# A change to a kernel

A Trainium2 kernel in Tile. Each change is traced through the code before it is run; then its result is given, and at the end why.

## The inputs

From the reference program:

~~~python
D_MODEL = 1024
BATCH = 1
SEQ = 512
DEPTH = 1
D_MIX = 2 * D_MODEL
D_ML = D_MIX // 2
N_ML_HEADS = 4
ML_HEAD_DIM = D_ML // N_ML_HEADS
QK_CONV = 4
ML_CHUNK = 128
D_CV = D_MIX - D_ML
CV_KERNEL = 31
N_IN = 2 * D_ML + D_ML + D_ML + 2 * N_ML_HEADS + 2 * D_CV
D_FF = ((8 * D_MODEL // 3 + 127) // 128) * 128
FFN_KERNEL = 3
N_MOD = 6
EPS = 1e-6
kernel_name = "hymba_style_mlstm_conformer_convffn_block"
_drawn_inputs = setup_inputs
def setup_inputs(seed: int = 0) -> dict:
    key = jax.random.key(seed)
    ks = jax.random.split(key, 24)
    def nrm(k, shape, scale):
        return jax.random.normal(k, shape, jnp.float32) * scale
    def gain(k, shape):
        return 1.0 + nrm(k, shape, 0.05)
    Ly = DEPTH
    fbias = jnp.linspace(3.0, 6.0, N_ML_HEADS, dtype=jnp.float32)[None, :] + nrm(ks[9], (Ly, N_ML_HEADS), 0.1)
    return {
        "x": nrm(ks[0], (BATCH, SEQ, D_MODEL), 1.0),
        "c": nrm(ks[1], (BATCH, D_MODEL), 1.0),
        "ada_w": nrm(ks[2], (Ly, D_MODEL, N_MOD * D_MODEL), 0.5 * D_MODEL ** -0.5),
        "ada_b": nrm(ks[3], (Ly, N_MOD * D_MODEL), 0.02),
        "mix_pre_g": gain(ks[4], (Ly, D_MODEL)),
        "mix_post_g": gain(ks[5], (Ly, D_MODEL)),
        "w_in": nrm(ks[6], (Ly, D_MODEL, N_IN), D_MODEL ** -0.5),
        "qk_conv_w": nrm(ks[7], (Ly, QK_CONV, 2 * D_ML), QK_CONV ** -0.5),
        "qk_conv_b": nrm(ks[8], (Ly, 2 * D_ML), 0.02),
        "igate_b": nrm(ks[10], (Ly, N_ML_HEADS), 0.1),
        "fgate_b": fbias,
        "ml_norm_g": gain(ks[11], (Ly, D_ML)),
        "cv_dw_w": nrm(ks[12], (Ly, CV_KERNEL, D_CV), CV_KERNEL ** -0.5),
        "cv_dw_b": nrm(ks[13], (Ly, D_CV), 0.02),
        "cv_ln_g": gain(ks[14], (Ly, D_CV)),
        "cv_ln_b": nrm(ks[15], (Ly, D_CV), 0.02),
        "w_out": nrm(ks[16], (Ly, D_MIX, D_MODEL), D_MIX ** -0.5),
        "ffn_pre_g": gain(ks[17], (Ly, D_MODEL)),
        "ffn_post_g": gain(ks[18], (Ly, D_MODEL)),
        "ffn_up": nrm(ks[19], (Ly, D_MODEL, 2 * D_FF), D_MODEL ** -0.5),
        "ffn_conv_w": nrm(ks[20], (Ly, FFN_KERNEL, 2 * D_FF), FFN_KERNEL ** -0.5),
        "ffn_conv_b": nrm(ks[21], (Ly, 2 * D_FF), 0.02),
        "ffn_down": nrm(ks[22], (Ly, D_FF, D_MODEL), D_FF ** -0.5),
    }
def setup_inputs(seed=0):
    import zlib
    import numpy as np
    out = dict(_drawn_inputs(seed))
    spreads = {}
    factors = {'mix_pre_g': 3.764,
     'mix_post_g': 3.507,
     'qk_conv_b': 64.0,
     'igate_b': 200.0,
     'ml_norm_g': 5.96,
     'cv_dw_b': 6.54,
     'cv_ln_g': 4.35,
     'cv_ln_b': 22.314,
     'ffn_pre_g': 3.004,
     'ffn_post_g': 3.99,
     'ffn_conv_b': 7.391}
    for name, (base, spread) in spreads.items():
        noise = np.random.default_rng([zlib.crc32(name.encode()), seed]).standard_normal(out[name].shape)
        drawn = base * np.exp(spread * noise) if base else spread * noise
        out[name] = __import__('jax').numpy.asarray(drawn.astype(out[name].dtype))
    for name, factor in factors.items():
        out[name] = (out[name] * factor).astype(out[name].dtype)
    return out
~~~

## The kernel

This version passes the check below. Parts that the changes do not touch are left out, as marked.

~~~python
from contextlib import ExitStack, contextmanager
import numpy as np
import concourse.bass as bass
import concourse.tile as tile
from concourse import mybir
from concourse._compat import with_exitstack
from concourse.masks import make_identity
F32 = mybir.dt.float32
F32R = mybir.dt.float32r
BF16 = mybir.dt.bfloat16
AF = mybir.ActivationFunctionType
ALU = mybir.AluOpType
PSUM = bass.MemoryType.PSUM
P = 128
D = 1024
T = 512
KT = D // P
NT = T // P
H = 4
DH = 256
DFF = 2816
NF = DFF // P
CK = 31
LATER = 100000
EPS = 1e-6
SLOTS = 44
ADAS = 2
SIDE = 5
CVS = 4
WSLOTS = 20
RAWS = 2
# ... lines 32 to 38 stand in the diff
    VEC[_name] = (_n, _n + _w)
    _n += _w
NVEC = _n
MIX = [*range(6), *range(8, 14), 6, 7, 14, 15]
@with_exitstack
def decoder_layer(ctx, tc, w_glu0, x, xT, c, adaT, vecs, w_glu, w_qko, w_v0, w_v, w_out, w_up, w_down, out):
    nc = tc.nc
    V, S, G, PE = nc.vector, nc.scalar, nc.gpsimd, nc.tensor
    const = ctx.enter_context(tc.tile_pool(name="const", bufs=1))
    slots = ctx.enter_context(tc.tile_pool(name="slots", bufs=SLOTS))
    wpool = ctx.enter_context(tc.tile_pool(name="wpool", bufs=WSLOTS))
    raws = ctx.enter_context(tc.tile_pool(name="raws", bufs=RAWS))
    upool = ctx.enter_context(tc.tile_pool(name="upool", bufs=1))
    dram = ctx.enter_context(tc.tile_pool(name="dram", bufs=1, space=bass.MemoryType.DRAM))
    adas = ctx.enter_context(tc.tile_pool(name="adas", bufs=ADAS))
    vpool = ctx.enter_context(tc.tile_pool(name="vpool", bufs=2))
    cvs = ctx.enter_context(tc.tile_pool(name="cvs", bufs=CVS))
    small = ctx.enter_context(tc.tile_pool(name="small", bufs=6))
    psum = ctx.enter_context(tc.tile_pool(name="psum", bufs=1, space=PSUM))
    @contextmanager
    def in_order():
        traced = nc.cur_bb.bb.instructions
        first = traced[-1]
        yield
        a = next(i for i in reversed(range(len(traced))) if traced[i] is first) + 1
        last = {}
        for ins in traced[a:]:
            if ins.engine in (V.engine, S.engine, G.engine):
                if ins.engine in last:
                    tc.add_manual_dep(ins, last[ins.engine].name, mybir.DependencyInfo(mybir.DependencyClass.NoSync, mybir.DependencyReason.DATA),
                                      reason="program order")
                last[ins.engine] = ins
    @contextmanager
    def given_order(table, heads_of):
        traced = nc.cur_bb.bb.instructions
        first = traced[-1]
        yield
        a = next(i for i in reversed(range(len(traced))) if traced[i] is first) + 1
        for eng, text in table.items():
            mine = [ins for ins in traced[a:] if ins.engine == eng.engine]
            runs = [[int(z) for z in t.split("-")] for t in text.split()]
            order = [k for r in runs for k in range(r[0], r[-1] + 1)]
            assert sorted(order) == list(range(len(mine)))
            for k, n in zip(order, order[1:]):
                tc.add_manual_dep(mine[n], mine[k].name, mybir.DependencyInfo(mybir.DependencyClass.NoSync, mybir.DependencyReason.DATA),
                                  reason="written order")
            if eng in heads_of:
                ahead = next(ins for ins in reversed(traced[:a]) if ins.engine == eng.engine)
                tc.add_manual_dep(mine[order[heads_of[eng]]], ahead.name, mybir.DependencyInfo(mybir.DependencyClass.NoSync, mybir.DependencyReason.DATA),
                                  reason="written order")
    def slot(name, dt=F32):
        return slots.tile([P, T], dt, tag="t", name=name)
    def mmbank(name):
        return psum.tile([P, T], F32, tag="mm", bufs=4, name=name)
    def atbank(name):
        return psum.tile([P, T], F32, tag="at", bufs=2, name=name)
    cspool = tc.tile_pool(name="cspool", bufs=1, space=PSUM)
    cps = cspool.__enter__().tile([P, D], F32, name="cps")
    cvpool = []
    def cvbank(name):
        return cvpool[0].tile([P, T], F32, tag="cv", name=name)
    ident = const.tile([P, P], F32, name="ident")
    make_identity(nc, ident)
    ones = const.tile([P, P], F32, name="ones")
    V.memset(ones, 1.0)
    tri = const.tile([P, P], F32, name="tri")
    G.affine_select(out=tri, in_=ones, pattern=[[1, P]], compare_op=ALU.is_ge, fill=0.0, base=0, channel_multiplier=-1)
    cmask = const.tile([P, P], F32, name="cmask")
    V.memset(cmask, 0.0)
    G.affine_select(out=cmask, in_=cmask, pattern=[[1, P]], compare_op=ALU.is_ge, fill=1e30, base=0, channel_multiplier=-1)
    zero = const.tile([P, 1], F32, name="zero")
    V.memset(zero, 0.0)
    mhalf = const.tile([P, NT], F32, name="mhalf")
    V.memset(mhalf, -0.5)
    vec = const.tile([P, NVEC], F32, name="vec")
    cb = const.tile([P, D], F32, name="cb")
# ... lines 115 to 121 stand in the diff
        a = VEC[name][0] + i
        return vec[:, a : a + 1]
    def vcols(name, i, n):
        a = VEC[name][0] + i
        return vec[:, a : a + n]
    for hf in range(2):
# ... lines 128 to 133 stand in the diff
        if i % 6 < 4 and 24 <= i < 40:
            r = spare[0][:, 2 * (i % 6) : 2 * (i % 6) + 2, :].rearrange("p j t -> p (j t)")
        else:
            r = adas.tile([P, D], F32, tag="ada", name=f"ada_{i}")
        nc.scalar.dma_start(r, adaT[i // 2][:, (i % 2) * D : (i % 2 + 1) * D])
        junk = small.tile([P, D], BF16, tag="junk", bufs=1, name=f"junk_{i}")
        t = V.scalar_tensor_tensor(out=junk, in0=r, scalar=1.0, in1=cb, op0=ALU.mult, op1=ALU.mult, accum_out=mod[:, i : i + 1])
        tc.add_manual_dep(t.ins, behind.ins.name, mybir.DependencyInfo(mybir.DependencyClass.NoSync, mybir.DependencyReason.DATA),
                          reason="order on VectorE")
    def ada_done(a, b):
        V.tensor_tensor(out=mod[:, a:b], in0=mod[:, a:b], in1=vcols("ada_b", a, b - a), op=ALU.add)
    def w_split(src, name, pool=None, tag="w", eng=None):
        n = src.shape[1]
        pool = pool or wpool
        hi = pool.tile([P, T], F32R, tag=tag, name=f"{name}h")
        lo = pool.tile([P, T], F32R, tag=tag, name=f"{name}l")
        S.activation(hi[:, :n], src, AF.Copy)
        (eng or G).tensor_tensor(out=lo[:, :n], in0=src, in1=hi[:, :n].bitcast(F32), op=ALU.subtract)
        return hi, lo
    def w_load(view, name, pool=None, tag="w"):
        n = view.shape[1]
        r = raws.tile([P, 2048], F32, tag="raw", name=name)
        nc.sync.dma_start(r[:, :n], view)
        return [w_split(r[:, a : min(a + T, n)], f"{name}_{a}", pool, tag) for a in range(0, n, T)]
    def blk(pieces, b):
        hi, lo = pieces[b // 4]
        a = (b % 4) * P
        return hi[:, a : a + P], lo[:, a : a + P]
    def mm3(ps, a, b, start, stop):
        PE.matmul(ps, a[0], b[0], start=start, stop=False)
        PE.matmul(ps, a[0], b[1], start=False, stop=False)
        PE.matmul(ps, a[1], b[0], start=False, stop=stop)
    def colsum(acc, n, name):
        ps = atbank(name)
        for i in range(n // P):
            PE.matmul(ps[:, i : i + 1], acc[:, i * P : (i + 1) * P], ones[:, :1], start=True, stop=True)
        return ps
    def bcast(col, n, name, bank=atbank):
        ps = bank(name)
        for i in range(n // P):
            PE.matmul(ps[:, i * P : (i + 1) * P], col[:, i : i + 1].to_broadcast([P, P]), ident, start=True, stop=True)
        return ps
    def rms_bcast(ps, n, scale, name, bank=atbank):
        m = n // P
        t = small.tile([P, NT], F32, tag="rt", name=f"{name}_t")
        V.tensor_scalar(out=t[:, :m], in0=ps[:, :m], scalar1=scale, scalar2=EPS, op0=ALU.mult, op1=ALU.add)
        r = small.tile([P, NT], F32, tag="rr", name=f"{name}_r")
        G.tensor_tensor(out=r[:, :m], in0=t[:, :m], in1=mhalf[:, :m], op=ALU.pow)
        return bcast(r, n, f"{name}_b", bank)
    def rms_factor(acc, n, scale, name):
        return rms_bcast(colsum(acc, n, f"{name}_s"), n, scale, name)
    RD = float(D) ** 0.5
    first = []
    def first_load(k):
        r = raws.tile([P, 2048], F32, tag="raw", name=f"ada{k}")
        for i in range(2):
            nc.sync.dma_start(r[:, i * D : (i + 1) * D], adaT[k][:, i * D : (i + 1) * D])
        first.append(r)
    first_load(0)
    nc.scalar.dma_start(vec[:, :FIRST], vecs[:, :FIRST])
    opening = in_order()
    opening.__enter__()
    xjunks = [slot(f"xjunk{hf}") for hf in range(2)]
    TURNED = KT // 2
    def x_turn(tt, xs):
        dg = slot(f"dg{tt}")[:, :P]
        V.tensor_scalar(out=dg, in0=ident, scalar1=xs[:, 1:], scalar2=None, op0=ALU.mult)
        for j in range(TURNED):
            PE.matmul(xT_ps[j][:, tt * P : (tt + 1) * P], xn[tt][j // NT][:, j % NT * P : (j % NT + 1) * P], dg, start=True, stop=True)
# ... lines 203 to 209 stand in the diff
                               accum_out=part[k][:, i : i + 1])
    xT_ps = [mmbank(f"xT{j}") for j in range(TURNED)]
    rb_ps = atbank("rb")
    last = None
    for tt in range(NT):
        if tt == 2:
            bp1 = const.tile([P, KT], F32, name="bp1")
            V.tensor_scalar(out=bp1, in0=vcols("ada_b", 0, 2 * KT).rearrange("p (j two) -> p j two", two=2)[:, :, 0], scalar1=1.0, scalar2=None,
                            op0=ALU.add)
            g32 = const.tile([P, KT], F32, name="g32")
            V.tensor_scalar(out=g32, in0=vcols("mix_pre_g", 0, KT), scalar1=RD, scalar2=None, op0=ALU.mult)
        xsq = small.tile([P, 2], F32, tag="adap", name=f"xsq{tt}")
        S.activation(xjunks[0], xn[tt][0], AF.Square, accum_out=xsq[:, :1])
        V.scalar_tensor_tensor(out=xjunks[1], in0=xn[tt][1], scalar=1.0, in1=xn[tt][1], op0=ALU.mult, op1=ALU.mult, accum_out=xsq[:, 1:])
        if tt == 1:
            S.activation(cb, cps, AF.Silu)
            cspool.__exit__(None, None, None)
# ... lines 227 to 236 stand in the diff
    xr = [slot(f"xr{j}") for j in range(KT)]
    def x_out(j, eng):
        if eng is S:
            S.activation(xr[j], xT_ps[j], AF.Copy)
        else:
            V.tensor_copy(xr[j], xT_ps[j])
    def u_tiles(name):
        hi = upool.tile([P, KT, T], F32R, tag="uh", name=f"{name}h")
        lo = upool.tile([P, KT, T], F32R, tag="ul", name=f"{name}l")
        return hi, lo, [(hi[:, j, :], lo[:, j, :]) for j in range(KT)]
    _, _, u = u_tiles("u")
    def make_u(j, src, n, gs, sh, rb, hi, lo, name):
        t = slots.tile([P, T], F32, tag="t", name=f"{name}t")[:, :n]
        V.scalar_tensor_tensor(out=t, in0=src, scalar=gs, in1=rb, op0=ALU.mult, op1=ALU.mult)
        S.activation(hi, t, AF.Identity, bias=sh)
        V.scalar_tensor_tensor(out=lo, in0=t, scalar=sh, in1=hi.bitcast(F32), op0=ALU.add, op1=ALU.subtract)
    glu_ps = {}
    G0 = 8
    glu_w = {}
    def glu_weights(i):
        glu_w[i] = w_load(w_glu[i], f"wglu{i}")
    banks0 = [mmbank(f"glu{i}") if i < 4 else atbank(f"glu{i}") if i < 6 else cvbank(f"glu{i}") for i in range(G0)]
    def passes(wk, k, which):
        for a, b in ((0, 0), (1, 0), (0, 1)):
            for i in which:
                PE.matmul(banks0[i], blk(wk, i)[a], u[k][b], start=k == 0 and a == b, stop=False)
    for k in range(KT):
        wk = {}
        r = adas.tile([P, D], F32, tag="ada", name=f"wglu0_{k}")
        nc.sync.dma_start(r, w_glu0[k])
        if k == 0:
            w_hi = wpool.tile([P, T], F32R, tag="w", name="wglu0_0_1h")
            S.activation(w_hi, r[:, T:], AF.Copy)
        if k + 1 < KT:
            first_load(k + 1)
        if k == 6:
            nc.sync.dma_start(vec[:, FIRST:], vecs[:, FIRST:])
        if 2 <= k <= TURNED + 1:
            j = TURNED + k - 2
# ... lines 276 to 282 stand in the diff
            w_lo = wpool.tile([P, T], F32R, tag="w", name="wglu0_0_1l")
            V.tensor_tensor(out=w_lo, in0=r[:, T:], in1=w_hi.bitcast(F32), op=ALU.subtract)
            wk[1] = w_hi, w_lo
            S.activation(hi, xT_ps[0], AF.Identity, scale=gs, bias=sh)
            S.activation(rb, rb_ps, AF.Copy)
            V.tensor_scalar(out=xr[0], in0=xT_ps[0], scalar1=gs, scalar2=sh, op0=ALU.mult, op1=ALU.add)
            V.tensor_tensor(out=lo, in0=xr[0], in1=hi.bitcast(F32), op=ALU.subtract)
            wk[0] = w_split(r[:, :T], "wglu0_0_0", eng=V)
            for j in range(1, TURNED):
                x_out(j, S)
            for i in range(2):
                ada_sum(1, i)
            passes(wk, k, (6, 7, 4, 5))
            passes(wk, k, range(4))
            continue
        if k >= TURNED:
            V.scalar_tensor_tensor(out=xr[k], in0=xr[k], scalar=gs, in1=rb, op0=ALU.mult, op1=ALU.mult)
        for b in range(2):
            wk[b] = w_split(r[:, b * T : (b + 1) * T], f"wglu0_{k}_{b}", eng=V)
        if k < TURNED:
            S.activation(hi, xr[k], AF.Identity, scale=gs, bias=sh)
            S.activation(xr[k], xr[k], AF.Identity, scale=gs, bias=sh)
        else:
            S.activation(hi, xr[k], AF.Identity, bias=sh)
        if k + 1 < KT:
            ada_sum(k + 1, 0)
        if k < TURNED:
            V.tensor_tensor(out=lo, in0=xr[k], in1=hi.bitcast(F32), op=ALU.subtract)
        else:
            last_u = V.scalar_tensor_tensor(out=lo, in0=xr[k], scalar=sh, in1=hi.bitcast(F32), op0=ALU.add, op1=ALU.subtract)
        if k + 1 < KT:
            ada_sum(k + 1, 1)
        if k < 4:
            passes(wk, k, range(G0))
        else:
            for i, ps in enumerate(banks0):
                mm3(ps, blk(wk, i), u[k], False, k == KT - 1)
    opening.__exit__(None, None, None)
    body = given_order({
        V: (
            "21 10 252 42 22 8-9 0-3 68 43-44 69 45 70 46 71 47 72 48 73 49 4 74 50 75 51 76 52 77 53 78 54 79 55 80 56 81 5 57 82 58 83 59 84 60 85 61 86 62 87 63 "
            "88 64 6 89 65 90 66 91 67 92-93 96-98 123 99 124 94-95 7 100 125 11 101 126 102 12 127 103 128 104 13 129 105 130 106 14 131 107 132 108 15 133 109 "
            "16-17 134 110 18 135 23 111 19 136 24 112 20 137 25 113 138 26 114 139 27 115 140 28 116 32 29 141 117 33 30 142 118 31 143 119 37 34 144 120 35 38 "
            "145 36 150 39 146 121-122 151 147 40 152-153 41 154-161 176 206 162 177 207 163 178 180 148-149 164 181 165 182 211-212 166 183 208 167 184 209 168 "
            "185 210 169 213 186 170 214 187 171 215 188 172 216 189 173 217 190 174 218 191-192 175 179 193 220 306 194 221 195 246 222 196 223 197 251 224 198 "
            "225 199 226 200 227 201 228 247-250 202 229 253 203 255 230 204 254 231 256-257 232 258 205 219 233-237 262 238 259 263 239 260 240 261 241-243 264 "
            "244 265-266 268-270 245 267 294 271 295 272 296 273-277 297 278 298 279 299 280-283 347 300 284-286 301-304 287-288 305 289-292 356-357 293 358 307 "
            "309 359 308 360 310-311 361 312 362-365 316 313 317 314-315 318-326 332-333 327 334-335 328-331 336-337 339-346 338 348-349 351 350 353 352 354-355 "
            "374 366 368 367 369-370 372 371 373 375 377 379 381 383 385 387 389 376 378 380 382 384 386 388 390-396 398 397 399-400 417 401-409 418-421 410-416 "
            "422 424 423 425-479 482-485 480 486-487 481 488-490 498-499 491-494 500 495 501 496-497 502-504 508-510 512 511 513 505-506 514-515 507 516-518 522 "
            "519-520 523 521 527 524 528 525 529 531 530 526 532-533 535 534 536 546-547 537-543 548 544 549-550 545 551-830 833 837 839 845 834 838 843 831 835 "
            "844 849 832 851 836 850 855 840 856 841-842 846-848 852-853 857 854 858-859 863 860 864 861 865 862 866-867 869 868 873-874 879 870 880 871-872 "
            "875-877 881 878 882-902"
        ),
        S: (
            "291 4 292 5-7 0 9-10 1 71-74 11 2-3 12 75 70 14 77-78 15 79 16-17 80 19-20 8 81 21-22 82 24-25 13 26-29 18 30-31 76 85 39 83 93 40 23 86-88 84 89-90 "
            "32-33 41 34 42-45 35-36 46 37-38 47 51 48-50 109 53 110 52 111-112 55 54 113-114 57 56 59 115 91 101 116 60 94-96 58 61 117 92 97 118 62 98 63-69 99 "
            "119 123 120-121 102-104 166 122 100 105 167 131 106 168-169 133 135-136 138-139 137 140 132 176-177 141 134 151-153 178 107 179 142-143 154 124-126 "
            "155-156 108 180 157 127-128 181 158-165 170-172 182 173 183 174 184 175 129 185 192 144-146 130 186 147 187-188 148 225 189 226 190 227 149 191 228 "
            "200 202-203 193-195 205-206 204 150 207 235 196 201 197 236 208 210-212 237 209 238 213-216 239-240 217-224 229 198 293 230 294 199 231 295 241 232 "
            "242 233 243 296 234 244 297-298 245 349 246-247 350 281 248 282 249 283 250 284 251 253-254 256-257 255 258 252 301-302 259 261-263 260 303-304 264 "
            "268-269 265-266 270 267 271 323-324 272-280 285-288 325 289 326 290 345 339 346-347 340 348 299-300 341 305-307 309 308 311 342 313 310 315 317 319 "
            "362 321 312 363 314 364 316 327 330 318 320 322 328 331 365 329 332-335 380 336-338 381-383 343-344 384 368-370 351 361 371 352 372 353 373-374 354 "
            "375 366 355 367 356 385 357 386-387 358 388 359 389 360 390-395 376-377 396 378 397 379 398-403 432-433 404-407 434-435 408-414 436-437 415-418 428 "
            "419 438-439 420-425 457-460 426-427 429-430 476-479 440 431 441-444 480-482 454 483 445 491-493 455 494 448 446-447 495-496 450 449 452 456 451 497 "
            "453 461 498 510-511 464-465 512 462 513 466 514-515 467 463 516 484 517 470 468-469 472 518 471 474 473 519 475 520 485 521-523 487 486 488 524 489 "
            "499 525 490 526 500 527-528 501 504 529 502-503 505-506 508 507 530 509 531-807 813 810 814 818 808 811 819 823 809 812 824 828 815 829 816-817 "
            "820-822 825-827 830-832 835 833 836 834 837-839 843-844 848 840 849 841-842 845-847 850-859"
        ),
        G: (
            "0-5 36 6 37 7 38 8 39 9 41 10-13 42 14-15 43 16-17 44 18-23 40 24 45-46 25 47-50 26-35 68-74 51 75 54 53 55 76 52 77 56 78 57 79 58 61 97 60 62 59 98 "
            "63 99 64 100-103 65 104 67 80 66 81 94 105 82 106 95 83 96 107-109 84 110 87 86 85 88 111-112 89 123 90 124-125 91 126 93 113-114 92 127 115 128 116 "
            "129-130 120-122 131-132 117 119 118 133-138 142-149 139-141 151-154 150 158-166 155-157 167-197 202-205 210-211 198-201 212-217 206-209 218-307"
        ),
    }, {V: 5, S: 1})
    body.__enter__()
    for i, ps in enumerate(banks0):
        glu_ps[i // 2, i % 2] = ps
# ... lines 361 to 364 left out
    def glu_gate(i):
        t = slot(f"gt{i}")
        S.activation(t, glu_ps[i, 1], AF.Tanh, scale=0.5)
        V.scalar_tensor_tensor(out=t, in0=t, scalar=1.0, in1=glu_ps[i, 0], op0=ALU.add, op1=ALU.mult)
# ... lines 369 to 381 left out
    cvw = const.tile([P, CK * KT], F32, name="cvw")
    behind(V.tensor_scalar(out=cvw, in0=vcols("cv_dw_w", 0, CK * KT), scalar1=0.5, scalar2=None, op0=ALU.mult), last_u)
    vs = [None] * H
    SPLIT = (H - 1,)
    gz = const.tile([P, NT, 2 * H], F32, name="gz")
    GB = 2 * H
    def make_v(h):
# ... lines 389 to 408 left out
        for tt, ps in enumerate(banks):
# ... lines 410 to 412 left out
            if h == 0:
                V.tensor_tensor(out=gz[:, tt, :], in0=ps[:, DH : DH + GB], in1=vcols("gate_b", 0, GB), op=ALU.add)
# ... lines 415 to 421 left out
        V.tensor_tensor(out=lo, in0=z, in1=hi.bitcast(F32), op=ALU.subtract)
        return hi, lo
    def conv4(ps, i, name):
        t = slot(f"{name}c")
        w = lambda tap: vcol("qk_conv_w", tap * 16 + i)
        S.activation(t, ps, AF.Identity, bias=vcol("qk_conv_b", i), scale=w(3))
        for d in range(1, 4):
            last_conv4[0] = V.scalar_tensor_tensor(out=t[:, d:], in0=ps[:, : T - d], scalar=w(3 - d), in1=t[:, d:], op0=ALU.mult, op1=ALU.add)
        S.activation(t, t, AF.Silu)
        return t
    ghalf = const.tile([P, KT], F32, name="ghalf")
    behind(V.tensor_scalar(out=ghalf, in0=vcols("ml_norm_g", 0, KT), scalar1=0.5, scalar2=None, op0=ALU.mult), last_u)
# ... lines 434 to 437 left out
    def head_load(h):
        pieces = []
        for part in range(3):
            pieces += w_load(w_qko[3 * h + part], f"wqko{h}_{part}")
# ... lines 442 to 458 left out
    def attention(h):
# ... lines 460 to 463 left out
        for cc in range(NT):
            n = NS[cc]
            sp = atbank(f"s{h}_{cc}")
            for d in range(2):
                if two:
                    mm3(sp[:, :n], [z[:, cc * P : (cc + 1) * P] for z in ks[d]], [z[:, cc * P :] for z in qs[d]], d == 0, d == 1)
                else:
                    PE.matmul(sp[:, :n], ks[d][:, cc * P : (cc + 1) * P], qs[d][:, cc * P :], start=d == 0, stop=d == 1)
            V.scalar_tensor_tensor(out=E[h][cc], in0=sp[:, :n], scalar=DH**-0.5, in1=E[h][cc], op0=ALU.mult, op1=ALU.mult)
# ... lines 473 to 479 left out
        for tt in range(NT):
            o = atbank(f"o{h}_{tt}")
            for cc in range(tt + 1):
                a = (tt - cc) * P
                if two:
                    (eh, el), (vh, vl) = [z[:, a : a + P] for z in E[h][cc]], vs[h][cc]
                    PE.matmul(o[:, : DH + 2], eh, vh, start=cc == 0, stop=False)
                    PE.matmul(o[:, :DH], eh, vl, start=False, stop=False)
                    PE.matmul(o[:, : DH + 2], el, vh, start=False, stop=cc == tt)
                else:
                    PE.matmul(o[:, : DH + 2], E[h][cc][:, a : a + P], vs[h][cc], start=cc == 0, stop=cc == tt)
# ... lines 491 to 498 left out
        V.tensor_tensor(out=dm, in0=dm, in1=em[:, :, h], op=ALU.max)
        G.tensor_tensor(out=dm, in0=dm, in1=dm, op=ALU.mult)
        G.tensor_tensor(out=ssq, in0=ssq, in1=dm, op=ALU.add)
        G.tensor_tensor(out=fac, in0=ssq, in1=mhalf, op=ALU.pow)
        for tt in range(NT):
            hv = hn[tt // 2][:, (tt % 2) * DH : (tt % 2 + 1) * DH]
            V.tensor_scalar(out=hv, in0=hv, scalar1=fac[:, tt : tt + 1], scalar2=None, op0=ALU.mult)
        yield
        for e in range(2):
            tp = atbank(f"hT{h}_{e}")
            for tt in range(NT):
                src = hn[tt // 2][:, (tt % 2) * DH + e * P : (tt % 2) * DH + (e + 1) * P]
                PE.transpose(tp[:, tt * P : (tt + 1) * P], src, ident)
            t = so[e]
            V.scalar_tensor_tensor(out=t, in0=t, scalar=1.0, in1=tp, op0=ALU.add, op1=ALU.mult)
# ... lines 514 to 516 left out
            last_lo[0] = V.scalar_tensor_tensor(out=lo, in0=t, scalar=g, in1=hi.bitcast(F32), op0=ALU.mult, op1=ALU.subtract)
# ... lines 518 to 520 left out
    def g16(name):
        return const.tile([P, NT, H], F32, name=name)
# ... lines 523 to 525 left out
    S.activation(fe, fa, AF.Exp, scale=-1.0)
    V.tensor_scalar(out=fu, in0=fe, scalar1=1.0, scalar2=None, op0=ALU.add)
    S.activation(fl, fu, AF.Ln)
    V.reciprocal(fr, fu)
    V.scalar_tensor_tensor(out=fa, in0=fu, scalar=-1.0, in1=fe, op0=ALU.add, op1=ALU.subtract)
    V.tensor_tensor(out=fr, in0=fr, in1=fa, op=ALU.mult)
    V.tensor_tensor(out=fl, in0=fl, in1=fr, op=ALU.subtract)
    V.scalar_tensor_tensor(out=lf, in0=fpre, scalar=0.0, in1=fl, op0=ALU.min, op1=ALU.subtract)
# ... lines 534 to 541 left out
    Ms = const.tile([P, T], F32R, name="Ms")
    V.memset(Ms.bitcast(F32), 0.0)
    rowsel = const.tile([P, H], F32R, name="rowsel")
    V.tensor_tensor(out=rowsel, in0=ident[:, :H], in1=ident[:, LOW : LOW + H], op=ALU.add)
    def make_E(h):
        mb = atbank(f"Mb{h}")
        PE.matmul(mb, rowsel[:, h : h + 1].to_broadcast([P, P]), Ms, start=True, stop=True)
        md = slot(f"Md{h}")
        V.tensor_tensor(out=md.rearrange("p (t m) -> p t m", t=NT), in0=mb.rearrange("p (t m) -> p t m", t=NT),
                        in1=cmask[:, None, :].to_broadcast([P, NT, P]), op=ALU.add)
# ... lines 552 to 563 left out
    for d in range(NT):
        PE.matmul(fps[:, d * H : NT * H], ones if d else tri, lf[:, : NT - d, :].rearrange("p t h -> p (t h)"), start=d == 0, stop=d == NT - 1)
    Fc, ga = g16("Fc"), g16("ga")
    V.tensor_copy(Fc, fv)
    V.tensor_tensor(out=ga, in0=gz[:, :, :H], in1=Fc, op=ALU.subtract)
    head_proj(0, 3)
    aps = atbank("aT")
    for tt in range(NT):
        PE.matmul(aps[:H, tt * P : (tt + 1) * P], ga[:, tt, :], ident, start=True, stop=True)
    Mr = slot("Mr")[:H, :]
    V.tensor_tensor_scan(out=Mr, data0=aps[:H, :], data1=zero[:H, :].to_broadcast([H, T]), initial=0.0, op0=ALU.max, op1=ALU.max)
    S.activation(Ms[:H, :], Mr, AF.Copy)
    V.tensor_tensor(out=Ms[LOW : LOW + H, :], in0=Mr, in1=Ms[:H, :].bitcast(F32), op=ALU.subtract)
# ... lines 577 to 579 left out
    for tt in range(NT):
        PE.matmul(mv[:, tt, :], Mr[:, tt * P : (tt + 1) * P], ident[:H, :H], start=True, stop=True)
    em = g16("em")
    V.tensor_tensor(out=em, in0=Fc, in1=mv, op=ALU.add)
    S.activation(em, em, AF.Exp, scale=-1.0)
    V.tensor_scalar(out=em, in0=em, scalar1=EPS**0.5, scalar2=None, op0=ALU.mult)
    head_proj(0, 5)
    make_E(0)
    RD = float(D) ** 0.5
    gains = const.tile([P, 4 * KT], F32, name="gains")
    rows_d = [dram.tile([D], F32, tag=f"row{i}", name=f"row_d{i}") for i in range(4)]
    def send_rows(a, n, queue=nc.scalar):
        ps = mmbank(f"gT{a}") if a == KT else atbank(f"gT{a}")
        PE.transpose(ps[:n, :P], gains[:, a : a + n], ident)
# ... lines 594 to 597 left out
    def row(i, make, name, queue=nc.scalar):
        rows = make(name) if make is not cvtile else [make(f"{name}r{hf}") for hf in range(2)]
        for hf, r in enumerate(rows):
            queue.dma_start(r, rows_d[i][hf * T : (hf + 1) * T].partition_broadcast(P))
        return rows
    def gain(i, first, g):
        V.scalar_tensor_tensor(out=gains[:, i * KT : (i + 1) * KT], in0=mod[:, first : first + KT], scalar=RD, in1=vcols(g, 0, KT),
                               op0=ALU.mult, op1=ALU.mult)
    x1_d = [[dram.tile([P, T], F32, tag=f"x1d{tt}_{hf}", name=f"x1d{tt}_{hf}") for hf in range(2)] for tt in range(NT)]
# ... lines 607 to 610 left out
        S.activation(junk, src, AF.Square, accum_out=col)
    def token_factor(sq, name):
        t = small.tile([P, 1], F32, tag="tt", name=f"{name}t")
        V.tensor_scalar(out=t, in0=sq[:, :1], scalar1=sq[:, 1:2], scalar2=D * EPS, op0=ALU.add, op1=ALU.add)
# ... lines 615 to 621 left out
    msq = const.tile([P, 2 * NT], F32, name="msq")
    def wo_rows(hf, g):
        return w_load(w_out[hf, g], f"wo{hf}_{g}")
# ... lines 625 to 629 left out
        for tt, ps in enumerate(mixa):
            mm3(ps, (hy[k][0][:, tok(tt)], hy[k][1][:, tok(tt)]), wo[0][n % 4], n == 0, n == 2 * KT - 1)
    ys = [None] * KT
    ysum = const.tile([P, T], F32, name="ysum")
    ysq = const.tile([P, T], F32, name="ysq")
    last_tap = [None]
    def cv_block(j, behind=None):
        tc.cur_priority += LATER
        cp = cvbank(f"cv{j}")
        w = lambda tap: cvw[:, tap * KT + j : tap * KT + j + 1]
        S.activation(cp, cvx[j], AF.Identity, bias=vcol("cv_dw_b", j), scale=w(CK - 1))
# ... lines 641 to 650 left out
        for d in range(SIDE + 1, CK):
            last_tap[0] = V.scalar_tensor_tensor(out=cp[:, d:], in0=cvx[j][:, : T - d], scalar=w(CK - 1 - d), in1=cp[:, d:], op0=ALU.mult, op1=ALU.add)
# ... lines 653 to 661 left out
        if j:
            mean_of = ys[0] if j == 1 else ysum
            dl = cvtile(f"ydl{j}")
            V.scalar_tensor_tensor(out=dl, in0=mean_of, scalar=-1.0 / j, in1=y, op0=ALU.mult, op1=ALU.add)
# ... lines 666 to 673 left out
    def norm_mean():
        tot = cvbank("ytot")
        PE.matmul(tot, ones, ysum, start=True, stop=True)
        dm = cvtile("ydm")
        V.scalar_tensor_tensor(out=dm, in0=tot, scalar=-1.0 / P, in1=ysum, op0=ALU.mult, op1=ALU.add)
        S.activation(dm, dm, AF.Square, scale=KT**-0.5)
        V.tensor_tensor(out=ysq, in0=ysq, in1=dm, op=ALU.add)
        for j in range(KT):
            V.scalar_tensor_tensor(out=ys[j], in0=tot, scalar=-1.0 / D, in1=ys[j], op0=ALU.mult, op1=ALU.add)
# ... lines 683 to 685 left out
    def norm_rows():
        yb = rms_bcast(yr[0], T, 1.0 / D, "ry", cvbank)
        for j in range(KT):
            V.tensor_tensor(out=ys[j], in0=ys[j], in1=yb, op=ALU.mult)
            S.activation(ys[j], ys[j], AF.Silu, bias=vcol("cv_ln_b", j), scale=vcol("cv_ln_g", j))
# ... lines 691 to 729 left out
    gain(0, 16, "mix_post_g")
# ... lines 731 to 758 left out
    x1 = [[slot(f"x1_{tt}_{hf}") for hf in range(2)] for tt in range(NT)]
    wide1 = vpool.tile([P, 2 * T + 8], F32, tag="vh", name="g1r")
    g1r = row(0, lambda n: [wide1[:, :T], wide1[:, T : 2 * T]], "g1")
    for tt in range(NT):
        for hf in range(2):
            nc.scalar.dma_start(x1[tt][hf], x[tok(tt), hf * T : (hf + 1) * T])
    for tt, ps in enumerate(mixa):
        V.tensor_tensor(out=mg[tt], in0=ps, in1=g1r[0], op=ALU.mult)
        sq_sum(ps, msq[:, 2 * tt : 2 * tt + 1], f"mixa{tt}")
    banks = [atbank(f"mixb{tt}") if tt < 2 else cvbank(f"mixb{tt}") for tt in range(NT)]
# ... lines 769 to 771 left out
        for tt, ps in enumerate(banks):
            mm3(ps, (hy[k][0][:, tok(tt)], hy[k][1][:, tok(tt)]), wo[n_ % 4], n_ == 0, False)
    V.scalar_tensor_tensor(out=gains[:, KT : 2 * KT], in0=sc2[:, :, 0], scalar=1.0, in1=vcols("ffn_pre_g", 0, KT), op0=ALU.add, op1=ALU.mult)
    V.tensor_scalar(out=gains[:, KT : 2 * KT], in0=gains[:, KT : 2 * KT], scalar1=RD, scalar2=None, op0=ALU.mult)
# ... lines 776 to 781 left out
    def chain_sums(tt):
        ps = banks[tt]
        sq_sum(ps, msq[:, 2 * tt + 1 : 2 * tt + 2], f"mixb{tt}")
        un = adas.tile([P, D], F32, tag="ada", name=f"un{tt}")
        uns[tt] = [un[:, :T], un[:, T:]]
        V.tensor_tensor(out=uns[tt][1], in0=ps, in1=g1r[1], op=ALU.mult)
        return token_factor(msq[:, 2 * tt : 2 * tt + 2], f"rm{tt}")
    def chain_x(tt, r):
        xsq = small.tile([P, 2], F32, tag="xsq", name=f"xsq{tt}")
        for hf, m in enumerate((mg[tt], uns[tt][1])):
            V.scalar_tensor_tensor(out=x1[tt][hf], in0=m, scalar=r, in1=x1[tt][hf], op0=ALU.mult, op1=ALU.add)
            sq_sum(x1[tt][hf], xsq[:, hf : hf + 1], f"x1_{tt}_{hf}")
        for hf, un in enumerate(uns[tt]):
            V.tensor_tensor(out=un, in0=x1[tt][hf], in1=gs2r[hf], op=ALU.mult)
        return token_factor(xsq, f"rf{tt}")
    def chain_u(tt, r):
        for hf, un in enumerate(uns[tt]):
            V.scalar_tensor_tensor(out=un, in0=un, scalar=r, in1=sh2r[hf], op0=ALU.mult, op1=ALU.add)
    turned = {}
    def turn_tile(tt):
        turned[tt] = [atbank(f"xT{tt}_{hf}") for hf in range(2)]
        for tp, un in zip(turned[tt], uns[tt]):
            for i in range(NT):
                PE.transpose(tp[:, i * P : (i + 1) * P], un[:, i * P : (i + 1) * P], ident)
    def turn_out(tt):
        for hf, tp in enumerate(turned[tt]):
            js = slice(NT * hf, NT * (hf + 1))
            part = tp.rearrange("p (j t) -> p j t", j=NT)
            hi, lo = (z[:, tt // 2, js, (tt % 2) * P : (tt % 2 + 1) * P] for z in (u2h, u2l))
            S.activation(hi, part, AF.Copy)
            last_lo[0] = V.tensor_tensor(out=lo, in0=part, in1=hi.bitcast(F32), op=ALU.subtract)
# ... lines 813 to 839 left out
    with in_order():
        for tt in range(3):
# ... lines 842 to 870 left out
        early.append([cvbank(f"up2_{half}") for half in range(2)])
# ... lines 872 to 881 left out
    for tt in range(NT):
        for hf in range(2):
            nc.scalar.dma_start(x1_d[tt][hf], x1[tt][hf])
    def halves(z):
        return z.rearrange("p (h t) -> p h t", h=2)
    def conv3(ps, i, name):
        t = cvtile(f"{name}c")
        w = lambda tap: vcol("ffn_conv_w", tap * 44 + i)
        S.activation(t, ps, AF.Identity, bias=vcol("ffn_conv_b", i), scale=w(2))
        for d in range(1, 3):
            V.scalar_tensor_tensor(out=t[:, d:], in0=ps[:, : T - d], scalar=w(2 - d), in1=t[:, d:], op0=ALU.mult, op1=ALU.add)
# ... lines 893 to 910 left out
        V.tensor_tensor(out=s1, in0=a21, in1=a22, op=ALU.add)
        V.tensor_tensor(out=a21, in0=a11, in1=a21, op=ALU.subtract)
        V.tensor_tensor(out=s2, in0=s1, in1=a11, op=ALU.subtract)
        V.tensor_tensor(out=s4, in0=a12, in1=s2, op=ALU.subtract)
# ... lines 915 to 941 left out
        V.tensor_tensor(out=b22, in0=b22, in1=b12, op=ALU.subtract)
        V.tensor_tensor(out=b12, in0=b12, in1=b11, op=ALU.subtract)
        V.tensor_tensor(out=b11, in0=b22, in1=b11, op=ALU.add)
        V.tensor_tensor(out=b21, in0=b21, in1=b11, op=ALU.subtract)
# ... lines 946 to 960 left out
        S.activation(lo, src, AF.Copy, scale=-1.0)
        G.dma_start(lo, src, accum_op=ALU.add)
        return hi, lo
    def form_product(ps, w, b, start, stop):
        for k in range(NT):
            a = tuple(z[:, k * P : (k + 1) * P] for z in w)
            for n, (x, y) in enumerate(((a[0], b[k][0]), (a[0], b[k][1]), (a[1], b[k][0]))):
                PE.matmul(ps, x, y, start=start and k == 0 and n == 0, stop=stop and k == NT - 1 and n == 2, skip_group_check=True)
# ... lines 969 to 981 left out
        V.tensor_tensor(out=u2, in0=X[:, :HT], in1=p15[:, :HT], op=ALU.add)
        V.tensor_tensor(out=Z[:, :HT], in0=Z[:, :HT], in1=u2, op=ALU.add)
        V.tensor_tensor(out=X[:, HT:], in0=X[:, HT:], in1=u2, op=ALU.add)
        V.tensor_tensor(out=Z[:, HT:], in0=Z[:, :HT], in1=p15[:, HT:], op=ALU.add)
# ... lines 986 to 993 left out
    def plain_unit(i):
# ... lines 995 to 1002 left out
        bank = cvbank if i == SUNITS[0] - 1 else mmbank
        return [plain_half(bank(f"up{i}_{half}"), pieces, half * KT) for half in range(2)]
    def unit_out(i, a, g, F):
        S.activation(g, g, AF.Silu)
        V.tensor_tensor(out=F[:, (i % 2) * T : (i % 2 + 1) * T], in0=a, in1=g, op=ALU.mult)
    def ada_fetch(i):
        r = adas.tile([P, D], F32, tag="ada", name=f"ada_{i}")
        nc.scalar.dma_start(r, adaT[i // 2][:, (i % 2) * D : (i % 2 + 1) * D])
        return r
    def ada_add(i, r):
        junk = small.tile([P, D], BF16, tag="junk", bufs=1, name=f"junk_{i}")
        V.scalar_tensor_tensor(out=junk, in0=r, scalar=1.0, in1=cb, op0=ALU.mult, op1=ALU.mult, accum_out=mod[:, i : i + 1])
# ... lines 1015 to 1045 left out
        V.tensor_tensor(out=t3, in0=b22, in1=b12, op=ALU.subtract)
        V.tensor_tensor(out=b12, in0=b12, in1=b11, op=ALU.subtract)
        V.tensor_tensor(out=b22, in0=b22, in1=b12, op=ALU.subtract)
# ... lines 1049 to 1066 left out
    fsq = const.tile([P, 2 * NT], F32, name="fsq")
    def load_g2(m):
        nc.sync.dma_start(kept[:, m % 5, :], g2_d[ORDER[m]])
    def part(form, q):
# ... lines 1071 to 1073 left out
    def prod1(m, which):
        (a11, s3), (s1, s2) = (halves_of(z) for z in (pairs[ORDER[m]] if m < NM - SPILLED else again[ORDER[m]]))
        ps, form, w = {"p1": (p1, a11, "b1"), "p5": (p5, s1, "t1"), "p7": (p7, s3, "t3"), "p6": (p6, s2, "t2")}[which]
        for q in range(2):
            mm3(ps[q], part(form, q), w1[m][w], m == 0, m == NM - 1)
# ... lines 1079 to 1093 left out
        behind_turn(V.tensor_tensor(out=r[2], in0=r[0], in1=r[2], op=ALU.subtract))
# ... lines 1095 to 1124 left out
    with in_order():
# ... lines 1126 to 1128 left out
        V.tensor_tensor(out=a11, in0=a11, in1=a21, op=ALU.subtract)
        V.tensor_tensor(out=a21, in0=a21, in1=a22, op=ALU.add)
# ... lines 1131 to 1133 left out
        V.tensor_tensor(out=a11, in0=a22, in1=a11, op=ALU.subtract)
# ... lines 1135 to 1138 left out
        before = i - 1, conv3(pa, i - 1, f"fa{i - 1}"), pg
        for m in range(MS, NM):
# ... lines 1141 to 1146 left out
            pa = plain_half(cvbank(f"up{j}_0"), value, 0)
# ... lines 1148 to 1172 left out
            if m == NM - 2:
                send_rows(3 * KT, KT)
                early_raw = adas.tile([P, D], F32, tag="ada", name="wd1_0")
                load1(0, [slot("wd1_0t"), early_raw[:, :T], early_raw[:, T:], slot("wd1_0b")])
            if m == NM - 1:
                wide = adas.tile([P, D], F32, tag="ada", name="g2r")
# ... lines 1179 to 1202 left out
            pg = plain_half(cvbank(f"up{j}_1"), gate, 0)
# ... lines 1204 to 1212 left out
            if m == MS + 4:
                ada_done(40, 48)
                gain(3, 40, "ffn_post_g")
# ... lines 1216 to 1223 left out
        p6 = [cvbank(f"p6_{q}") for q in range(2)]
# ... lines 1225 to 1290 left out
    def prod2(m, which, q):
        a12, a22, s4 = g2[m]
        ps, form, w = {"p2": (p1, a12, "b2"), "p3": (p5, s4, "b4"), "p4": (p7, a22, "t4")}[which]
        a, b = part(form, q), w2[m][w]
        for i, (x, y) in enumerate(((a[0], b[0]), (a[0], b[1]), (a[1], b[0]))):
            PE.matmul(ps[q], x, y, start=False, stop=m == NM - 1 and i == 2, skip_group_check=True)
    for q in range(2):
        sq_sum(sp5[q], fsq[:, 2 * (2 + q) + 1 : 2 * (2 + q) + 2], f"c22_{q}")
    for q in range(2):
        V.tensor_tensor(out=sp5[q], in0=sp5[q], in1=g2r[1], op=ALU.mult)
    xrs = []
    for m in range(NM):
# ... lines 1303 to 1305 left out
        if m > 1:
            forms2(m)
            w2[m] = parts2(m) if m < M2 else parts2(m, 2, 3) | parts2(m, 0, 2)
        for tt in {1: (0, 1), 2: (2,), 3: (3,)}.get(m, ()):
            xrs.append([cvtile(f"xr{tt}_{hf}") if tt < 2 else slot(f"xr{tt}_{hf}") for hf in range(2)])
            for hf in range(2):
                nc.sync.dma_start(xrs[tt][hf], x1_d[tt][hf])
        if m + 3 < NM:
            load2(m + 3)
        if m + 5 < NM:
            load_g2(m + 5)
        if 0 < m < M2:
            for which in ("p2", "p3", "p4"):
                for n in (0, 1) if m == 1 else (m,):
                    for q in range(2):
                        prod2(n, which, q)
    def last_products(tt):
        for which in ("p2", "p3") if tt < 2 else ("p4",):
            for m in range(M2, NM):
                prod2(m, which, tt % 2)
    def last(tt, hf):
        if tt >= 2:
            return p7[tt % 2] if hf == 0 else sp5[tt % 2]
        return (p5 if hf else p1)[tt]
    def last_square(tt, hf):
        sq_sum(last(tt, hf), fsq[:, 2 * tt + hf : 2 * tt + hf + 1], f"dn{tt}_{hf}")
    scaled = {(2 + q, 1): sp5[q] for q in range(2)}
    def last_scale(tt, hf):
        scaled[tt, hf] = m = slot(f"fo{tt}_{hf}")
        V.tensor_tensor(out=m, in0=last(tt, hf), in1=g2r[hf], op=ALU.mult)
    def last_factor(tt):
        return token_factor(fsq[:, 2 * tt : 2 * tt + 2], f"ro{tt}")
    def last_out(tt, r, hf):
        m = scaled[tt, hf]
        V.scalar_tensor_tensor(out=m, in0=m, scalar=r, in1=xrs[tt][hf], op0=ALU.mult, op1=ALU.add)
        (nc.scalar if hf and tt == 1 else nc.sync).dma_start(out[tok(tt), hf * T : (hf + 1) * T], m)
    with in_order():
        last_products(2)
        last_products(3)
        last_square(2, 0)
        r2 = last_factor(2)
        last_scale(2, 0)
        last_out(2, r2, 1)
        last_out(2, r2, 0)
        last_products(0)
        last_square(3, 0)
        r3 = last_factor(3)
        last_scale(3, 0)
        last_out(3, r3, 1)
        last_out(3, r3, 0)
        last_square(0, 0)
        last_scale(0, 0)
        last_products(1)
        last_square(0, 1)
        r0 = last_factor(0)
        last_scale(0, 1)
        last_out(0, r0, 0)
        last_out(0, r0, 1)
        last_square(1, 0)
        last_scale(1, 0)
        last_square(1, 1)
        r1 = last_factor(1)
        last_scale(1, 1)
        last_out(1, r1, 0)
        last_out(1, r1, 1)
    body.__exit__(None, None, None)
def _layout(i):
    f = lambda n: np.asarray(i[n])
    c_ = np.ascontiguousarray
    w_in = f("w_in")[0]
    def cols(w, n0):
        return w[:, n0 : n0 + P].reshape(-1, P, P).transpose(1, 0, 2)
    def tiles(w, starts, per):
        blocks = [cols(w, s).reshape(P, -1) for s in starts]
        return c_(np.stack([np.concatenate(blocks[a : a + per], 1) for a in range(0, len(blocks), per)]))
    vec = lambda v: v.reshape(-1, P).T
    taps = lambda w: np.concatenate([vec(r) for r in w], 1)
    gate_b = np.concatenate([f("igate_b")[0], f("fgate_b")[0]])
# ... lines 1384 to 1391 stand in the diff
    vw = lambda w: c_(w.reshape(2, 4, P, -1).transpose(0, 2, 1, 3).reshape(2, P, -1))
    parts = [vecs[n] if n in vecs else vec(f(n)[0]) for n in VEC]
    qko = [(base + h * DH + e * P) for h in range(H) for base in (0, D, 3 * D) for e in range(2)]
    a0 = 4 * D + 2 * H
    wo = f("w_out")[0]
    return {
        "w_glu0": c_(np.stack([cols(w_in, a0 + b * D + j * P) for j in range(4) for b in range(2)]).transpose(2, 1, 0, 3).reshape(KT, P, 8 * P)),
        "x": c_(f("x")[0]),
        "xT": c_(f("x")[0].T.reshape(KT, P, T)[KT // 2 :]),
        "c": c_(f("c")[0]),
        "adaT": c_(adaT.reshape(24, 2, P, D).transpose(0, 2, 1, 3).reshape(24, P, 2 * D)),
        "vecs": c_(np.concatenate(parts, 1)),
        "w_glu": tiles(w_in, [a0 + b * D + j * P for j in range(KT) for b in range(2)], 2),
        "w_qko": tiles(w_in, qko, 2),
        "w_v0": vw(np.concatenate([w_in[:, 2 * D : 2 * D + DH], w_in[:, 4 * D : a0]], 1)),
        "w_v": c_(np.stack([vw(w_in[:, 2 * D + h * DH : 2 * D + (h + 1) * DH]) for h in range(1, H)])),
        "w_out": c_(wo.reshape(2 * KT, P, 2, T)[MIX].reshape(4, NT, P, 2, T).transpose(3, 0, 2, 1, 4).reshape(2, 4, P, 4 * T)),
        "w_up": tiles(f("ffn_up")[0], [b * DFF + j * P for j in range(NF) for b in range(2)], 2),
        "w_down": c_(f("ffn_down")[0].reshape(NF // 2, 2, P, 2, T).transpose(0, 2, 1, 3, 4).reshape(NF // 2, P, 4, T)[:, :, [2, 0, 1, 3]]
                     .reshape(NF // 2, P, 2 * D)),
    }
def kernel(**inputs):
    import concourse.bacc as bacc
    from concourse.bass_utils import run_bass_kernel_spmd
    nc = bacc.Bacc("TRN2", target_bir_lowering=False, num_devices=1, dynamic_dma_scratch_size=1024)
    arrays, args = {}, []
    for name, a in _layout(inputs).items():
        arrays[f"in_{name}"] = a
        args.append(nc.dram_tensor(f"in_{name}", a.shape, mybir.dt.from_np(a.dtype), kind="ExternalInput").ap())
    out = nc.dram_tensor("out", (T, D), F32, kind="ExternalOutput").ap()
    with tile.TileContext(nc, schedule_with_timeline_sim=True) as tc:
        with tc.manual_schedule(engines={mybir.EngineType.SP, mybir.EngineType.PE}):
            decoder_layer(tc, *args, out)
    r = run_bass_kernel_spmd(nc, [arrays], core_ids=[0])
    got = r.results[0]["out"]
    return got.reshape(1, T, D)
~~~

## The check

Each version is built for the chip and then run in the instruction-level simulator with its race detector on. The run must end, and the outputs must be finite and agree with the reference within bounds. A version can fail by a data race, a semaphore race, a deadlock, NaN or inf, wrong values, a read of memory that it has not written, or a refusal by the build. The simulator fills memory that was never written with NaN and refuses most reads of bytes that still belong to an earlier tile. Tile gives a tile its slot at its first write; tiles of one tag take their slots in the order in which the code first writes them, while other ready work may be reordered; a deadlock over slots is found when the kernel is built. The race detector takes semaphore waits and drains, with what follows from them, as order. Queue order serves between TensorE's matmuls and transposes, except in the row-tile case below; on another engine it does not order a compute instruction's write after an earlier compute instruction's read, whatever the distance. It also counts as data races, when nothing orders them, two engines on one PSUM bank and 32-partition quadrant, reads included; two matmuls from different row tiles of one tiling mode into one bank and quadrant; and two Pool instructions in which different Q7 cores both read or both write the same 16 partitions, the cores being counted from each operand's start partition. A wait on an engine's compute instruction covers its earlier compute instructions. Most reads of SBUF or PSUM bytes last written under another tensor's name are refused, padding included.

## Change 1, to the kernel above

~~~diff
--- before.py
+++ after.py
@@ -32,7 +32,7 @@
 VEC = {}
 _n = 0
 for _name, _w in [
-    ("ada_b", 48), ("mix_pre_g", 8), ("mix_post_g", 8), ("ffn_pre_g", 8), ("ffn_post_g", 8),
+    ("c_col", 8), ("ada_b", 48), ("mix_pre_g", 8), ("mix_post_g", 8), ("ffn_pre_g", 8), ("ffn_post_g", 8),
     ("ml_norm_g", 8), ("cv_dw_b", 8), ("cv_ln_g", 8), ("cv_ln_b", 8), ("qk_conv_b", 16),
     ("ffn_conv_b", 44), ("qk_conv_w", 64), ("cv_dw_w", 248), ("ffn_conv_w", 132), ("gate_b", 32),
 ]:
@@ -115,7 +115,10 @@
     nc.sync.dma_start(cb[:1, :], c.rearrange("(a n) -> a n", a=1))
     xall = upool.tile([P, NT, D], F32, tag="ul", name="xall")
     xn = [[xall[:, tt, hf * T : (hf + 1) * T] for hf in range(2)] for tt in range(NT)]
-    for tt in range(NT):
+    for tt in range(2):
+        for hf in range(2):
+            (nc.scalar if hf else nc.sync).dma_start(xn[tt][hf], x[tt * P : (tt + 1) * P, hf * T : (hf + 1) * T])
+    for tt in range(2, NT):
         (nc.scalar if tt % 2 else nc.sync).dma_start(xall[:, tt, :], x[tt * P : (tt + 1) * P, :])
     FIRST = VEC["mix_pre_g"][1]
     def vcol(name, i):
@@ -128,6 +131,8 @@
         PE.matmul(cps[:, hf * T : (hf + 1) * T], ones[:1, :], cb[:1, hf * T : (hf + 1) * T], start=True, stop=True)
     first_silu = const.tile([P, 1], F32, name="first_silu")
     S.activation(first_silu, zero, AF.Silu)
+    scol = const.tile([P, KT], F32, name="scol")
+    S.activation(scol, vcols("c_col", 0, KT), AF.Silu)
     mod = const.tile([P, 48], F32, name="mod")
     spare = []
     def ada_block(i, behind):
@@ -203,7 +208,7 @@
         PE.matmul(rb_ps[:, tt * P : (tt + 1) * P], ones, dg, start=True, stop=True)
     part = {}
     def ada_sum(k, i):
-        if i == 0:
+        if k not in part:
             part[k] = small.tile([P, 2], F32, tag="adap", name=f"adap{k}")
         junk = small.tile([P, D], BF16, tag="junk", bufs=1, name=f"junk{k}_{i}")
         V.scalar_tensor_tensor(out=junk, in0=first[k][:, i * D : (i + 1) * D], scalar=1.0, in1=cb, op0=ALU.mult, op1=ALU.mult,
@@ -227,10 +232,13 @@
             cvpool.append(ctx.enter_context(tc.tile_pool(name="cvpool", bufs=2, space=PSUM)))
         if tt:
             x_turn(tt - 1, last)
+        if tt == NT - 1:
+            scale_ps = cvbank("scale0")[:, :1]
+            for k in range(KT):
+                PE.matmul(scale_ps, first[0][:, k * P : (k + 1) * P], scol[:, k : k + 1], start=k == 0, stop=k == KT - 1)
         last = small.tile([P, 2], F32, tag="gsk", name=f"xs{tt}")
         V.tensor_scalar(out=last[:, :1], in0=xsq[:, :1], scalar1=xsq[:, 1:], scalar2=D * EPS, op0=ALU.add, op1=ALU.add)
         G.tensor_tensor(out=last[:, 1:], in0=last[:, :1], in1=mhalf[:, :1], op=ALU.pow)
-    ada_sum(0, 0)
     x_turn(NT - 1, last)
     rb = slot("rb_s")
     ada_sum(0, 1)
@@ -276,7 +284,7 @@
             nc.sync.dma_start(xr[j], xT[j - TURNED])
         gsk = small.tile([P, 2], F32, tag="gsk", name=f"gsk{k}")
         gs, sh = gsk[:, :1], gsk[:, 1:]
-        V.tensor_scalar(out=gs, in0=part[k][:, :1], scalar1=bp1[:, k : k + 1], scalar2=g32[:, k : k + 1], op0=ALU.add, op1=ALU.mult)
+        V.tensor_scalar(out=gs, in0=part[k][:, :1] if k else scale_ps, scalar1=bp1[:, k : k + 1], scalar2=g32[:, k : k + 1], op0=ALU.add, op1=ALU.mult)
         V.tensor_scalar(out=sh, in0=part[k][:, 1:], scalar1=vcol("ada_b", 2 * k + 1), scalar2=None, op0=ALU.add)
         hi, lo = u[k]
         if k == 0:
@@ -1384,8 +1392,9 @@
     ada_order = [b * KT + j for j in range(KT) for b in (1, 0)] + [2 * KT + j for j in range(KT)]
     ada_order += [b * KT + j for j in range(KT) for b in (4, 3)] + [5 * KT + j for j in range(KT)]
     adaT = f("ada_w")[0].T.reshape(48, P, D)[ada_order]
+    adaT[0] = adaT[0].reshape(P, KT, P).transpose(2, 1, 0).reshape(P, D)
     vecs = {
-        "ada_b": vec(f("ada_b")[0])[:, ada_order],
+        "c_col": vec(f("c")[0]), "ada_b": vec(f("ada_b")[0])[:, ada_order],
         "gate_b": np.broadcast_to(np.tile(gate_b, NT), (P, NT * 2 * H)),
         "qk_conv_w": taps(f("qk_conv_w")[0]), "cv_dw_w": taps(f("cv_dw_w")[0]), "ffn_conv_w": taps(f("ffn_conv_w")[0]),
     }
~~~

### Trace

1. Hunks in order.
- `VEC`: inserts `("c_col", 8)` first. Columns: `c_col` 0-7, `ada_b` 8-55, `mix_pre_g` 56-63. `NVEC` grows by 8.
- x loads: token tiles 0 and 1 come in halves, one on sync and one on scalar. Tiles 2 and 3 stay whole. Buffer `xall`, tag "ul".
- New const tile `scol` [P, 8], written by `S.activation(scol, vcols("c_col", 0, KT), AF.Silu)`.
- `ada_sum`: `part[k]` is created when `k not in part`.
- At `tt == NT - 1`: `scale_ps = cvbank("scale0")[:, :1]`, 8 matmuls of `first[0]` blocks against `scol` columns. `ada_sum(0, 0)` goes.
- `gs` for k = 0 reads `scale_ps` instead of `part[0][:, :1]`.
- `_layout`: `adaT[0]` is rearranged and `c_col` is added to `vecs`.

2. Names and offsets in `vec`. `_n` accumulates, so every named range shifts together. `FIRST = VEC["mix_pre_g"][1]` becomes 64, and the two loads `vec[:, :FIRST]` and `vec[:, FIRST:]` meet there. On the host, `parts` walks `VEC` in its order; `vec(f("c")[0])` takes 1024 values to (8, 128).T = (128, 8), with [p, k] = c[128k + p]. Width 8 matches. The added width is 32 bytes a partition, plus a small tile for `scol`; the growth is small and the total cannot be formed.

3. The split x loads. For tt = 0 and 1, hf = 0 writes columns 0-511 and hf = 1 writes 512-1023. Tiles 2 and 3 are whole rows, sync for 2 and scalar for 3. All four tiles are covered once, through disjoint ranges of one tile, and the readers `xn[tt][hf]` name the same tile. Tile places the waits.

4. Rearranged weights. `f("ada_w")[0].T.reshape(48, P, D)[ada_order]` is a fancy index and so a fresh writable array. `adaT[0]` is [m, d]. `reshape(P, KT, P)` gives [m, k, p], and transpose(2, 1, 0) gives [p, k, m], so column 128k + m of row p holds W[m, 128k + p]. The right-hand side is an independent copy once the transposed array is reshaped. `_layout` then pairs blocks 0 and 1 into `adaT[0]` of the input, where columns 0-1023 are block 0. `first_load(0)` puts these at `first[0][:, :D]`.

5. The product. As in `lhsT.T @ rhs`, trip k = 0 gives out[m] = sum over p of W[m, p] * scol[p, 0] with start; k = 3 adds d = 384-511; k = 7 adds d = 896-1023 with stop. The sum is the dot product that `ada_sum(0, 0)` formed against `cb` = silu(c). Operands are F32 in SBUF, and the output is one column in PSUM: legal. The arithmetic agrees if `scol` holds silu(c).

6. PSUM slots. `cvpool` is opened at tt = 1 with two banks after `cspool` closes; tt = 3 comes later. First writes of tag "cv": `scale0`, then `glu6`, then `glu7` in `passes(wk, 0, (6, 7, 4, 5))`. Could `glu7` wait for ever on `scale0`? The last reader of `scale0` is the k = 0 `gs` operation, which needs `g32`, `bp1` and the eight matmuls, all ahead of that pass on TensorE. The suspicion closes on `V.tensor_scalar(out=gs, in0=part[k][:, :1] if k else scale_ps, ...)` preceding `passes`. The bank total is 4 + 2 + 2 = 8.

7. The `gs` operand: one PSUM tensor input [P, 1], two SBUF pointer scalars and an SBUF output. VectorE may take one tensor from PSUM. `bp1` already holds ada_b + 1 for the scale. `part[0]` is now created by `ada_sum(0, 1)`, which writes only column 1, and only `part[k][:, 1:]` is read at k = 0. No unwritten column is met there.

8. Who writes `vec[:, 0:8]` before `scol` reads it? `vec = const.tile([P, NVEC], F32, name="vec")` only names the tile. The lines that follow, up to the activation, are the `cb` tile and its load, `xall` and its loads, `FIRST`, `vcol`, `vcols`, the two `PE.matmul` into `cps`, `first_silu` and its activation. None writes `vec`. The first write is `nc.scalar.dma_start(vec[:, :FIRST], vecs[:, :FIRST])`, which stands after `first_load(0)`, far below the helper definitions. Its other write is at `k == 6`. No left-out lines lie in this stretch; lines 115 to 121 and 128 to 133 are shown in the diff.

9. Could the tracer still place the load first? Tile derives dependencies from the order in which accesses are traced. The activation is traced as a read of columns 0-7 with no earlier writer, so it gets no read-after-write edge. The DMA traced afterwards takes a write-after-read edge to it, which forces the DMA behind the activation. So the wrong order is fixed rather than left to chance. `in_order` is entered later and adds nothing here. Before the change the first readers of `vec` were the `bp1` and `g32` lines at tt = 2, after the load.

10. What the read meets. `vec` gets its slot at its first write, which has not happened at the activation; either way its bytes hold nothing written under that name. Memory never written is NaN in the simulator. If it were let through, `scol`, `scale_ps`, `gs` for k = 0, `u[0]` and every projection would be NaN, and that is a consequence of the read.

11. Remaining neighbours. The removed `ada_sum(0, 0)` carried no wait that others need: `first[0]` is still read by `ada_sum(0, 1)` and by the matmuls, and its release covers both. The body's `given_order` tables count instructions traced after `opening.__exit__`, so the counts stay. `junk` has one buffer and its order on VectorE is unaffected.

12. Weighing. Layout, product, bank rotation and operand rules hold. The `scol` activation reads `vec[:, 0:8]` ahead of the only DMA that fills it, certain on every schedule. The forecast is a read of memory never written. Less likely, the same fault shows as NaN downstream or as a refusal while the kernel is built, since the tile has no slot at that read.

Verdict before the run: it reads memory that it has not written, or goes out of bounds (chance of passing: 3 in 100).

### Result

The version read memory that it had not written, or went out of bounds.

~~~text
RuntimeError: Attempt to read data for sbuf tensor vec_111 (id: 12) accessed memory that's uninitialized
~~~

## Trying a fix

Step 8 of the trace found this. The message's `vec_111` is the tile `vec`, whose columns 0 to 7 the activation into `scol` reads before `vec[:, :FIRST]` is loaded. A repair must trace that load first; moving the activation directly behind it leaves the queue's DMA order alone.

~~~diff
--- before.py
+++ after.py
@@ -133,5 +133,4 @@
     S.activation(first_silu, zero, AF.Silu)
     scol = const.tile([P, KT], F32, name="scol")
-    S.activation(scol, vcols("c_col", 0, KT), AF.Silu)
     mod = const.tile([P, 48], F32, name="mod")
     spare = []
@@ -197,4 +196,5 @@
     first_load(0)
     nc.scalar.dma_start(vec[:, :FIRST], vecs[:, :FIRST])
+    S.activation(scol, vcols("c_col", 0, KT), AF.Silu)
     opening = in_order()
     opening.__enter__()
~~~

The activation is now traced after the load of columns 0 to 63, so Tile makes it wait for that DMA, and the eight matmuls at `tt == NT - 1` wait for `scol`. It stands before `opening` and outside the counted tables of `given_order`. No tile is added, and the space already passed the build. What remains is a fault hidden behind the first, in the rotation of the two "cv" banks or in the rearranged `adaT[0]`; both recount correctly. Chance of passing: 88 in 100.

The patched version passed the check.

The run confirms that the read of `vec` is now covered and that nothing hidden behind it fails the check; the patched version was not run on a chip. The patch cures the fault, adds no wait beyond the one that the data needs, and gives up no part of the change. The code shows another place to mend: trace the load of `vec[:, :FIRST]` above the activation's old place.

## Why change 1 failed

The deciding rules are that Tile builds its dependencies from the order in which accesses are traced, and the check's, that a version can fail by a read of memory that it has not written.

In the kernel before the change the printed early readers of `vec`, the lines that make `bp1` and `g32`, are traced at `tt == 2`, after the load, and that protected them.

A chip would be harmed too: ScalarE would apply Silu to whatever SBUF held, since the activation does not wait for the load; the load, traced after it, is the one that waits.

The trace in hindsight. The forecast was right. Step 8 decided it, by listing the lines between the naming of `vec` and the activation and finding no write; step 9 rightly explained why the tracer could not put the load first.

Step 11 holds for the patched version too: the moved activation stands before `opening`, so no instruction is added or removed after `opening.__exit__`.

The result settles the doubt in steps 10 and 12: the simulator refused the read, rather than NaN surfacing downstream or the build refusing. The patched version keeps the layout of step 4, the product of step 5 and the bank rotation of step 6, and passes with them. No deciding step rested on left-out lines.

To carry over. When a change adds or moves up a read of a tile, find the writes that fill the bytes it reads and confirm that they stand above the read in traced order, since Tile gives a read no wait for a write traced later.
